# A change to a kernel

A Trainium2 kernel in raw Bass. Each change is traced through the code before it is run; then its result is given, and at the end why.

## The inputs

From the reference program:

~~~python
D_MODEL = 1024
BATCH = 1
SEQ = 1024
DEPTH = 1
POOL_WIDTH = D_MODEL // 2
POOL_GROUPS = 4
POOL_GROUP_DIM = POOL_WIDTH // POOL_GROUPS
POOL_WINDOWS = (2, 4, 8, 16)
N_HEADS = 8
HEAD_DIM = 64
ATTN_WIDTH = N_HEADS * HEAD_DIM
KV_DIM = HEAD_DIM
IDX_HEADS = 8
IDX_DIM = 64
TOPK_MAX = 256
ROPE_THETA = 500000.0
ROT_DIM = HEAD_DIM // 4
Q_BLOCK = 128
EPS = 1e-6
IN_SIZES = (
    POOL_WIDTH,
    POOL_WIDTH,
    ATTN_WIDTH,
    KV_DIM,
    KV_DIM,
    ATTN_WIDTH,
    IDX_HEADS * IDX_DIM,
    IDX_DIM,
    IDX_HEADS,
    D_MODEL,
    D_MODEL,
)
IN_WIDTH = 2 * POOL_WIDTH + 2 * ATTN_WIDTH + 2 * KV_DIM + IDX_HEADS * IDX_DIM + IDX_DIM + IDX_HEADS + 2 * D_MODEL
kernel_name = "hybrid_pool_dsa_gated_block"
_drawn_inputs = setup_inputs
def setup_inputs(seed: int = 0) -> dict:
    key = jax.random.key(seed)
    ks = jax.random.split(key, 16)
    f32 = jnp.float32
    x = jax.random.normal(ks[0], (BATCH, SEQ, D_MODEL), f32)
    c = jax.random.normal(ks[1], (BATCH, D_MODEL), f32)
    offsets = jax.random.randint(ks[2], (BATCH, 1), 0, 1024, dtype=jnp.int32)
    positions = offsets + jnp.arange(SEQ, dtype=jnp.int32)[None, :]
    w_ada = jax.random.normal(ks[3], (DEPTH, D_MODEL, 3 * D_MODEL), f32) * (0.5 * D_MODEL ** -0.5)
    b_ada = jax.random.normal(ks[4], (DEPTH, 3 * D_MODEL), f32) * 0.02
    norm_gain = 1.0 + 0.02 * jax.random.normal(ks[5], (DEPTH, D_MODEL), f32)
    w_in = jax.random.normal(ks[6], (DEPTH, D_MODEL, IN_WIDTH), f32) * D_MODEL ** -0.5
    w_pool_group = jax.random.normal(ks[7], (DEPTH, POOL_GROUPS, POOL_GROUP_DIM, POOL_GROUP_DIM), f32) * POOL_GROUP_DIM ** -0.5
    pool_scale = 1.0 + 0.02 * jax.random.normal(ks[8], (DEPTH, POOL_WIDTH), f32)
    q_norm_gain = 1.0 + 0.02 * jax.random.normal(ks[9], (DEPTH, HEAD_DIM), f32)
    k_norm_gain = 1.0 + 0.02 * jax.random.normal(ks[10], (DEPTH, HEAD_DIM), f32)
    w_branch_a = jax.random.normal(ks[11], (DEPTH, POOL_WIDTH, D_MODEL), f32) * POOL_WIDTH ** -0.5
    w_branch_b = jax.random.normal(ks[12], (DEPTH, ATTN_WIDTH, D_MODEL), f32) * ATTN_WIDTH ** -0.5
    w_out = jax.random.normal(ks[13], (DEPTH, D_MODEL, D_MODEL), f32) * D_MODEL ** -0.5
    return {"x": x, "c": c, "positions": positions, "w_ada": w_ada, "b_ada": b_ada,
            "norm_gain": norm_gain, "w_in": w_in, "w_pool_group": w_pool_group,
            "pool_scale": pool_scale, "q_norm_gain": q_norm_gain, "k_norm_gain": k_norm_gain,
            "w_branch_a": w_branch_a, "w_branch_b": w_branch_b, "w_out": w_out}
def setup_inputs(seed=0):
    import zlib
    import numpy as np
    out = dict(_drawn_inputs(seed))
    spreads = {}
    factors = {'b_ada': 6.435,
     'norm_gain': 8.0,
     'pool_scale': 8.0,
     'q_norm_gain': 8.0,
     'k_norm_gain': 8.0}
    for name, (base, spread) in spreads.items():
        noise = np.random.default_rng([zlib.crc32(name.encode()), seed]).standard_normal(out[name].shape)
        drawn = base * np.exp(spread * noise) if base else spread * noise
        out[name] = __import__('jax').numpy.asarray(drawn.astype(out[name].dtype))
    for name, factor in factors.items():
        out[name] = (out[name] * factor).astype(out[name].dtype)
    return out
~~~

## The kernel

This version passes the check below. Parts that the changes do not touch are left out, as marked.

~~~python
from contextlib import ExitStack
import numpy as np
import concourse.bass as bass
from concourse import mybir
F32, F32R, BF16, I32, U8 = (mybir.dt.float32, mybir.dt.float32r, mybir.dt.bfloat16, mybir.dt.int32, mybir.dt.uint8)
ACT, ALU, AX = mybir.ActivationFunctionType, mybir.AluOpType, mybir.AxisListType
P = 128
D = 1024
L = 1024
NT = L // P
KD = D // P
HALF = 512
H, HD = 8, 64
ROT = HD // 4
NF = ROT // 2
THETA = 500000.0
TOPK = min(256, L // 4)
FREE_BLOCKS = TOPK // P
NSEL = NT - FREE_BLOCKS
EPS = 1e-6
GROUPS = 4
KA = 512 // P
CW = 256
IDX_SCALE = float(H ** -0.5 * HD ** -0.5)
ATT_SCALE = float(HD ** -0.5)
MAGIC = 12582912.0
TWO_PI = (6.28125, 0.0019340515136718750, 1.2556416e-06)
# ... lines 28 to 31 left out
KR_KI, KR_WI, KR_K, KR_V, KR_W = 0, 64, 72, 136, 200
# ... lines 33 to 38 left out
def hybrid_layer(nc, x, c, positions, w_ada, b_ada, norm_gain, w_in, w_pool_group, pool_scale,
# ... lines 40 to 43 left out
    def cols(src, first, kt=KD):
# ... lines 45 to 65 left out
    for i in range(4):
        add(("wb", i), cols(w_branch_b, CW * i, KA))
# ... lines 68 to 73 stand in the diff
    for n, (ci, _) in enumerate(pieces):
# ... lines 75 to 90 left out
        Q_STEP[H * (b - 1) + 3], Q_STEP[H * (b - 1) + 5] = (b, 0), (b, 1)
# ... lines 92 to 101 stand in the diff
    for i in range(2):
        pp_uses += [("zb", i, t) for t in range(NT)]
# ... lines 104 to 114 left out
    PP_HT = len(pp_uses)
    pp_bank = [n % 2 for n in range(PP_HT)]
# ... lines 117 to 137 left out
    pp_at = {use: n for n, use in enumerate(pp_uses)}
    pp_prev, pp_done, pp_sig = [], [], []
    last_in, na, nv, full = {}, 0, 0, 0
    for n, use in enumerate(pp_uses):
# ... lines 142 to 144 left out
        by_dve = not by_act or use[0] == "yb"
# ... lines 146 to 151 stand in the diff
        name = [k for k, v in name_of.items() if v == ci][0]
# ... lines 153 to 178 left out
    pt_at, pt_done, na, nv = {}, [], 0, 0
    for n, (key, who) in enumerate(pt_uses):
        pt_at[key] = n
# ... lines 182 to 188 left out
    ps_at, ps_done, na, nv = {}, [], 0, 0
    for n, (key, who) in enumerate(ps_uses):
        ps_at[key] = n
        na += who == "a"
        nv += who == "v"
# ... lines 194 to 199 stand in the diff
        def sb(name, shape, dt=F32):
            return alloc(ctx, name, shape, dt)
        def sem(name):
            return ctx.enter_context(nc.semaphore(name))
        ident = sb("ident", [P, P])
        ident_b = sb("ident_b", [P, P], BF16)
        prefix = sb("prefix", [P, L], BF16)
        diag_bias = sb("diag_bias", [P, P], BF16)
        ident_r = sb("ident_r", [P, P], F32R)
        ones = sb("ones", [P, P])
        col = sb("col", [P, 28])
        pos_col = sb("pos_col", [P, NT])
        gains = sb("gains", [P, 2 * HD])
        c_col = sb("c_col", [P, KD])
        c_silu = sb("c_silu", [P, KD])
        shift = sb("shift", [P, 2 * KD])
        gmul = sb("gmul", [P, KD])
        rot_c = sb("rot_c", [P, NT, ROT])
        rot_s = sb("rot_s", [P, NT, ROT])
        ssx, rx, nx = sb("ssx", [P, NT]), sb("rx", [P, NT]), sb("nx", [P, NT])
        ssq, rq, nq = sb("ssq", [P, NT * H]), sb("rq", [P, NT * H]), sb("nq", [P, NT * H])
# ... lines 221 to 233 left out
        w_hi, w_lo = sb("w_hi", [P, 2, KD, CW], F32R), sb("w_lo", [P, 2, KD, CW], F32R)
        def zone(kib, *tenants):
# ... lines 236 to 239 left out
            sb(f"zone_{kib}".replace(".", "_"), [P, int(kib * 256)])
# ... lines 241 to 247 stand in the diff
                q_stk=alloc(s, "q_stk", [P, H, 2 * HD], F32R), qT=alloc(s, "qT", [P, 2, H, P], F32R),
                prob=alloc(s, "prob", [P, 3, L]),
# ... lines 250 to 257 left out
        (h_raw, wg_raw, col_rows, pos_i, pos_f, gain_row, angle, turns, reduced, trig), score, (y_row, prob_3) = zone(
            16.5, tenants_start,
# ... lines 260 to 266 stand in the diff
                kr = alloc(k, "kr", [P, NT, KR_W])
# ... lines 268 to 273 left out
            qi = alloc(s, "qi", [P, NSEL, H * HD])
# ... lines 275 to 312 left out
        (x_in, xT, ada_acc, kv_hi, kv_lo), ta, tc = zone(70.5, tenants_first, tenants_a, tenants_c)
        q_all, qi, kiT, qi_stk, qiT, kr, kst, rel, zb_out, q_sq = ta
# ... lines 315 to 319 left out
        pp = [ctx.enter_context(nc.psum_tensor(f"pp{i}", [P, 512], F32)) for i in range(2)]
        pt = [ctx.enter_context(nc.psum_tensor(f"pt{i}", [P, 512], F32)) for i in range(2)]
        ps = [ctx.enter_context(nc.psum_tensor(f"ps{i}", [P, 1024], F32)) for i in range(2)]
        q_dram = nc.dram_tensor("q_spill", [L, H * HD], F32).ap()
        zb_dram = nc.dram_tensor("zb_spill", [L, H * HD], F32).ap()
        sga_dram = nc.dram_tensor("sga_spill", [D, L], F32).ap()
        sgb_dram = nc.dram_tensor("sgb_spill", [D, L], F32).ap()
# ... lines 327 to 334 stand in the diff
        w_hi_done, w_lo_done = sem("w_hi_done"), sem("w_lo_done")
# ... lines 336 to 344 stand in the diff
        var_ready = sem("var_ready")
# ... lines 346 to 375 left out
        def wait_out(eng, n):
            if OUT_HOME[n] == "pt":
                eng.wait_ge(pt_full, pt_at[("out", n)] + 1)
                return pt[pt_at[("out", n)] % 2]
            if OUT_HOME[n] == "pp":
                eng.wait_ge(pp_full, pp_sig[pp_at[("out", n)]])
# ... lines 382 to 392 stand in the diff
            sp.dma_start(col_rows[0:8, :], norm_gain.rearrange("a (r p) -> (a r) p", p=P)).then_inc(cols_in, 16)
            sp.dma_start(col_rows[8:12, :], pool_scale.rearrange("a (r p) -> (a r) p", p=P)).then_inc(cols_in, 16)
            sp.dma_start(col_rows[12:28, :], b_ada[:, 0:2 * D].rearrange("a (r p) -> (a r) p", p=P)).then_inc(cols_in, 16)
            sp.dma_start(pos_i[:], positions.rearrange("a (r p) -> (a r) p", p=P)).then_inc(cols_in, 16)
            sp.dma_start(gain_row[:, 0:HD], q_norm_gain).then_inc(rows_in, 16)
            sp.dma_start(gain_row[:, HD:2 * HD], k_norm_gain).then_inc(rows_in, 16)
            ada = w_ada.rearrange("(p k) n -> p k n", k=KD)
            def load_piece(n):
                ci, p = pieces[n]
                if n >= RAW:
                    sp.wait_ge(w_lo_done, n - RAW + 1)
                for src, first, width, to in chunks[ci][1]:
                    view = src.rearrange("(k p) n -> p k n", p=P)
                    sp.dma_start(w_raw[:, n % RAW, :, to:to + width],
# ... lines 407 to 426 stand in the diff
                m, f = UNITS[u]
                r = (2 * i + m) * P
                if n >= 4:
                    sp.wait_ge(ma_out[n % 4], 16 * (n // 4))
# ... lines 431 to 450 left out
            def load_z(b):
                if b >= 2:
                    sp.wait_ge(y_done, 2 * (b - 1))
                sp.dma_start(z_row[:, b % 2, :], zb_dram[b * P:(b + 1) * P, :]).then_inc(z_in[b % 2], 16)
            def load_x_row(n):
                i, t = n // NT, n % NT
                if n >= 4:
# ... lines 458 to 464 stand in the diff
                load_sga(n)
            load_piece(nxt)
            sp.wait_ge(pp_full, PP_HT)
            sp.wait_ge(q_spilled, 16 * NT)
# ... lines 469 to 520 left out
        def split_home(n):
            ci, p = pieces[n]
            width = sum(w for _, _, w, _ in chunks[ci][1])
            if ci == name_of["kv"]:
                return kv_hi[:, 4 * p:4 * p + 4, :], kv_lo[:, 4 * p:4 * p + 4, :], w_raw[:, n % RAW, :, 0:width]
            return (w_hi[:, slot(ci), 4 * p:4 * p + 4, 0:width], w_lo[:, slot(ci), 4 * p:4 * p + 4, 0:width],
                    w_raw[:, n % RAW, :, 0:width])
        def split_piece_hi(act, n):
            hi, _, raw = split_home(n)
            act.wait_ge(raw_in[n % RAW], raw_ready[n])
            nc.scalar.activation(hi, raw, ACT.Copy).then_inc(w_hi_done, 1)
        def split_piece_lo(pool, n):
            hi, lo, raw = split_home(n)
            pool.wait_ge(w_hi_done, n + 1)
            nc.gpsimd.tensor_tensor(lo, raw, hi.bitcast(F32), ALU.subtract).then_inc(w_lo_done, 1)
# ... lines 536 to 551 left out
        MERGE_AFTER = {HEADS + 5: 0, HEADS + 6: 1}
# ... lines 553 to 559 stand in the diff
        @block.tensor
        def _(pe):
            def pp_claim(use):
                n = pp_at[use]
                if pp_prev[n] is not None:
                    wait_done(pe, pp_done[pp_prev[n]], pp_free_a, pp_free_v)
                return pp[pp_bank[n]]
# ... lines 567 to 571 left out
            def ps_claim(key):
                n = ps_at[key]
                if n >= 2:
                    wait_done(pe, ps_done[n - 2], ps_free_a, ps_free_v)
                return ps[n % 2]
            def product(o, a_hi, a_lo, b_hi, b_lo, first, last):
                nc.tensor.matmul(o, a_hi, b_hi, start=first, stop=False)
                nc.tensor.matmul(o, a_hi, b_lo, start=False, stop=False)
# ... lines 580 to 588 stand in the diff
                o = pp_claim(use)
                s, tok, ch = slot(ci), slice(f * HALF, (f + 1) * HALF), slice(m * P, (m + 1) * P)
# ... lines 591 to 593 left out
                last.then_inc(pp_full, 1)
            def yb_transposes(b):
                pe.wait_ge(y_done, 2 * b + 2)
                o = pt_claim(("yb", b)) if b >= YB_PT else pp_claim(("yb", b))
# ... lines 598 to 604 stand in the diff
            nc.tensor.transpose(o[:, 32:32 + NT], pos_f[:], ident[0:NT, 0:NT]).then_inc(pt_full, 1)
            pe.wait_ge(rows_in, 32)
            o = pt_claim("gains")
            nc.tensor.matmul(o[:, 0:2 * HD], ones[0:1, :], gain_row[:], start=True, stop=True).then_inc(pt_full, 1)
# ... lines 609 to 662 stand in the diff
                for k in range(KD):
                    if first and k % 4 == 0:
# ... lines 665 to 677 stand in the diff
# ... lines 678 to 707 left out
                rows_tile("qi", i, t)
# ... lines 709 to 890 left out
            for i in range(4):
                ci = name_of[("wo", i)]
                pe.wait_ge(w_lo_done, pieces_through[ci])
                for t in range(NT):
# ... lines 895 to 898 left out
                    tok = slice(t * P, (t + 1) * P)
# ... lines 900 to 904 left out
        def _(act):
            for t in range(NT // 2):
                act.dma_start(x_in[:, t, :], x[t * P:(t + 1) * P, :]).then_inc(x_tile_in[t], 16)
            act.wait_ge(consts, 1)
# ... lines 909 to 914 stand in the diff
            def square(t):
                act.wait_ge(x_tile_in[t], 16)
                junk_x = (h_raw if t >= NT // 2 else xT)[:, 0:2, :].rearrange("p a q -> p (a q)")
                nc.scalar.activation(junk_x, x_in[:, t, :], ACT.Square, accum_out=ssx[:, t:t + 1]).then_inc(ssx_done, 1)
                act.drain()
            def sqrt_half(f):
# ... lines 921 to 955 stand in the diff
            def pooled_round(g):
                act.wait_ge(ua_used, g + 1)
                nc.scalar.activation(yT_hi[:, g, :], win[:, 0, :], ACT.Copy).then_inc(pooled_hi, 1)
            def yb_hi(b):
                o = pt_take(("yb", b)) if b >= YB_PT else pp_take(("yb", b))
# ... lines 961 to 992 stand in the diff
            def q_tile(i, t):
                o = pp_take(("q", i, t))
                nc.scalar.activation(q_all[:, t, i * CW:(i + 1) * CW], o[:, 0:CW], ACT.Copy).then_inc(pp_free_a, 1)
# ... lines 996 to 1228 left out
        def _(pool):
# ... lines 1230 to 1243 left out
            gp.affine_select(out=diag_bias[:], in_=diag_bias[:], compare_op=ALU.is_ge, fill=NEG_BIAS, base=0,
                             pattern=[[-1, P]], channel_multiplier=1)
# ... lines 1246 to 1259 stand in the diff
            gp.tensor_tensor(wg_lo[:], wg_raw[:], wg_hi[:].bitcast(F32), ALU.subtract).then_inc(wg_lo_done, 1)
# ... lines 1261 to 1273 left out
            def ya_rest(n):
                g, f = n // 2, n % 2
                tok = slice(f * HALF, (f + 1) * HALF)
                pool.wait_ge(ya_hi, n + 1)
                nc.gpsimd.tensor_tensor(yT_lo[:, g, tok], z_silu[:, g % 2, tok], yT_hi[:, g, tok].bitcast(F32),
                                        ALU.subtract).then_inc(ya_lo, 1)
# ... lines 1280 to 1286 stand in the diff
                    qi_split_lo(FREE_BLOCKS)
# ... lines 1288 to 1294 left out
            def causal_scores(b):
                pool.wait_ge(block_scored, b - FREE_BLOCKS + 1)
                own = slice(score_at(b) + b * P, score_at(b) + (b + 1) * P)
# ... lines 1298 to 1430 left out
        def _(dve):
            v = nc.vector
            for k in range(31):
                v.memset(bit_i[:, k:k + 1], 1 << (30 - k))
# ... lines 1435 to 1552 stand in the diff
            v.tensor_copy(rot_c[:, :, NF:ROT], cos)
            v.tensor_scalar(rot_s[:, :, 0:NF], sin, -1.0, None, ALU.mult)
            v.tensor_copy(rot_s[:, :, NF:ROT], sin)
# ... lines 1556 to 1562 stand in the diff
            tmp_b = score[:, NT * ROT:2 * NT * ROT].rearrange("p (t r) -> p t r", r=ROT)
# ... lines 1564 to 1719 left out
                    dve.sem_inc(pt_free_v if OUT_HOME[n] == "pt" else pp_free_v, 1)
# ... lines 1721 to 1757 left out
                    v.tensor_tensor_reduce(prob[i % 4][:, 0:keys(b)], ps[ps_at[("S", i)] % 2][:, 0:keys(b)],
                                           bias[:, bias_at(b):bias_at(b + 1)], -ATT_SCALE, 3.0e38, ALU.add, ALU.min,
                                           neg_max[:, i % 4:i % 4 + 1]).then_inc(logit_done, 1)
# ... lines 1761 to 1803 left out
~~~

## The check

Each version is built for the chip and then run in the instruction-level simulator with its race detector on. The run must end, and the outputs must be finite and agree with the reference within bounds. A version can fail by a data race, a semaphore race, a deadlock, NaN or inf, wrong values, a read of memory that it has not written, or a refusal by the build. The simulator fills memory that was never written with NaN and refuses most reads of bytes that still belong to an earlier tile.

## Change 1, to the kernel above

~~~diff
--- before.py
+++ after.py
@@ -68,6 +68,7 @@
     for i in range(4):
         add(("wo", i), cols(w_out, CW * i))
     pieces = [(ci, p) for ci, (kt, _) in enumerate(chunks) for p in range(kt // 4)]
+    pieces[3], pieces[4] = pieces[4], pieces[3]
     pieces_through = [sum(k // 4 for k, _ in chunks[:ci + 1]) for ci in range(len(chunks))]
     RAW = 3
     raw_ready, got = [], [0] * RAW
@@ -92,10 +93,9 @@
     assert all(i >= max(H * b + 15, max(WA_STEP) + 1) for i, b in YB_STEP.items())
     assert len(YB_STEP) == NT and max(WA_STEP) < min(YB_STEP)
     pp_uses = []
-    EARLY = [(0, 2), (0, 3), (1, 2), (1, 3)]
+    EARLY = [2, 3]
     LATE = [(0, 4), (0, 5), (0, 6), (0, 7), (1, 4), (1, 5), (1, 6), (1, 7)]
-    pp_uses += [("kv", 0, 0), ("kv", 0, 1)] + [("qi", i, t) for i, t in EARLY]
-    pp_uses += [("kv", 0, 4), ("kv", 0, 5)] + [("qi", i, t) for i, t in LATE]
+    pp_uses += [("qi2", t) for t in EARLY] + [("qi", i, t) for i, t in LATE]
     Q_ORDER = [(0, 0), (0, 1), (1, 0), (1, 1)] + [(i, t) for t in range(2, NT) for i in range(2)]
     Q_FIRST = 4
     pp_uses += [("q", i, t) for i, t in Q_ORDER]
@@ -146,6 +146,8 @@
         na, nv, full = na + by_act, nv + by_dve, full + (use[0] != "pv")
         pp_done.append((na if by_act else 0, nv if by_dve else 0))
         pp_sig.append(full)
+    def qi_last(t):
+        return ("qi2", t) if t in EARLY else ("qi", 1, t)
     def slot(ci):
         return (ci - 1) % 2
     def chunk_done(ci):
@@ -194,6 +196,8 @@
         ps_done.append((na if who == "a" else 0, nv if who == "v" else 0))
     def ps_value(key):
         return ps_at[key] + 1
+    PAIRS = KD // 2
+    PE_ROWS = [[0, 1, 4, 5, 6], [0, 4, 5, 6], [4, 5], [4, 5]]
     with ExitStack() as ctx:
         def alloc(stack, name, shape, dt=F32):
             return stack.enter_context(nc.sbuf_tensor(name, shape, dt))
@@ -241,7 +245,7 @@
             return got
         ada_w, (hT_hi, hT_lo), att, (mT_hi, mT_lo) = zone(
             64,
-            lambda s: alloc(s, "ada_w", [P, KD, 2 * D]),
+            lambda s: (alloc(s, "ada_w0", [P, KD, L]), alloc(s, "ada_w1", [P, KD, L])),
             lambda s: (alloc(s, "hT_hi", [P, KD, L], F32R), alloc(s, "hT_lo", [P, KD, L], F32R)),
             lambda s: dict(
                 q_row=alloc(s, "q_row", [P, H * HD]), z_row=alloc(s, "z_row", [P, 2, H * HD]),
@@ -260,7 +264,7 @@
             lambda s: alloc(s, "score", [P, score_at(NT)]),
             lambda s: (alloc(s, "y_row", [P, Y_ROWS, H * HD]), alloc(s, "prob_3", [P, L])))
         def tenants_first(s):
-            return (alloc(s, "x_in", [P, NT, D]), alloc(s, "xT", [P, KD, HALF]), alloc(s, "ada_acc", [P, 2 * D]),
+            return (alloc(s, "x_in", [P, NT, D]), alloc(s, "xT", [P, KD, HALF]), alloc(s, "ada_acc", [P, 2, HALF]),
                     alloc(s, "kv_hi", [P, KD, KR_W], F32R), alloc(s, "kv_lo", [P, KD, KR_W], F32R))
         def tenants_a(s):
             with ExitStack() as k:
@@ -327,8 +331,7 @@
         ma_dram = nc.dram_tensor("ma_spill", [D, L], F32).ap()
         c_in, cols_in, rows_in, group_in = sem("c_in"), sem("cols_in"), sem("rows_in"), sem("group_in")
         x_tile_in = [sem(f"x_tile_in{t}") for t in range(NT)]
-        ada_in = [sem(f"ada_in{k}") for k in range(KD)]
-        ada_end = [sem(f"ada_end{i}") for i in range(4)]
+        ada_in = [[sem(f"ada_in{p}_{r}") for r in range(2)] for p in range(PAIRS)]
         raw_in = [sem(f"raw_in{i}") for i in range(RAW)]
         consts = sem("consts")
         dve_ready = sem("dve_ready")
@@ -336,9 +339,10 @@
         pp_full, pp_free_a, pp_free_v = sem("pp_full"), sem("pp_free_a"), sem("pp_free_v")
         pt_full, pt_free_a, pt_free_v = sem("pt_full"), sem("pt_free_a"), sem("pt_free_v")
         ps_full, ps_free_a, ps_free_v = sem("ps_full"), sem("ps_free_a"), sem("ps_free_v")
-        ada_sum = sem("ada_sum")
+        ada_sum, ada_used_p = sem("ada_sum"), sem("ada_used_p")
+        mod_full, mod_read, gmul_ready = sem("mod_full"), sem("mod_read"), sem("gmul_ready")
         c_silu_done, ssx_done, sqrt_done, trig_done = sem("c_silu_done"), sem("ssx_done"), sem("sqrt_done"), sem("trig_done")
-        xn_done, h_raw_done = sem("xn_done"), sem("h_raw_done")
+        xn_a, xn_v, h_raw_done = sem("xn_a"), sem("xn_v"), sem("h_raw_done")
         hT_hi_done, hT_lo_v, hT_lo_p = sem("hT_hi_done"), sem("hT_lo_v"), sem("hT_lo_p")
         wg_hi_done, wg_lo_done = sem("wg_hi_done"), sem("wg_lo_done")
         qi_roped, kst_ready = sem("qi_roped"), sem("kst_ready")
@@ -382,11 +386,10 @@
                 return pp[0]
             eng.wait_ge(out_full, n + 1)
             return ps[0][:, HALF:2 * HALF]
-        V_POS, V_COL, V_SIN = 1, 2, 3
-        V_MEAN, V_RSQRT = {0: 4, 1: 6}, {0: 5, 1: 7}
-        ADA_COLS = 2 * D // P
-        ADA_PE = 1
-        PARTS = ADA_PE + 1
+        V_POS, V_SIN = 1, 6
+        V_MEAN, V_RSQRT = {0: 2, 1: 4}, {0: 3, 1: 5}
+        def ada_rows(p):
+            return ada_w[p % 2][:, :, HALF:2 * HALF]
         @block.sync
         def _(sp):
             sp.dma_start(c_col[:], c.rearrange("a (p k) -> p (a k)", k=KD)).then_inc(c_in, 16)
@@ -407,20 +410,26 @@
                                  view[:, 4 * p:4 * p + 4, first:first + width]).then_inc(raw_in[n % RAW], 16)
             def load_x(t):
                 sp.dma_start(x_in[:, t, :], x[t * P:(t + 1) * P, :]).then_inc(x_tile_in[t], 16)
+            def load_ada(p):
+                if p >= 2:
+                    sp.wait_ge(ada_sum, p - 1)
+                    sp.wait_ge(ada_used_p, p - 1)
+                for r in range(2):
+                    for part in range(2):
+                        sp.dma_start(ada_rows(p)[:, 4 * r:4 * r + 4, part * CW:(part + 1) * CW],
+                                     ada[:, 4 * r:4 * r + 4, part * D + p * CW:part * D + (p + 1) * CW]).then_inc(ada_in[p][r], 16)
             load_piece(0)
             load_piece(1)
-            for k in range(KD - 1):
-                sp.dma_start(ada_w[:, k, :], ada[:, k, 0:2 * D]).then_inc(ada_in[k], 16)
-            for i in range(4):
-                ch = slice(i * HALF, (i + 1) * HALF)
-                sp.dma_start(ada_w[:, KD - 1, ch], ada[:, KD - 1, ch]).then_inc(ada_end[i], 16)
             load_piece(2)
-            load_x(4)
-            load_x(5)
+            load_ada(0)
             load_piece(3)
-            load_x(6)
-            load_x(7)
+            load_ada(1)
             load_piece(4)
+            load_ada(2)
+            load_piece(5)
+            load_ada(3)
+            for t in range(NT // 2, NT):
+                load_x(t)
             sp.dma_start(wg_raw[:], w_group.rearrange("g c d -> c g d")).then_inc(group_in, 16)
             def load_sga(n):
                 i, u = n // 4, n % 4
@@ -458,7 +467,7 @@
                     sp.wait_ge(o_row_done, n - 3)
                 sp.dma_start(x_row[:, n % 4, :], x[t * P:(t + 1) * P, i * CW:(i + 1) * CW]).then_inc(x_row_in[n % 4], 16)
             first_wa = pieces_through[name_of[("wa", 0)] - 1]
-            for n in range(5, first_wa + 4):
+            for n in range(6, first_wa + 4):
                 load_piece(n)
             nxt = first_wa + 4
             for n in range(3):
@@ -553,7 +562,6 @@
         assert sum(WB_AFTER.values()) == 3 * KA
         Q_STEPS = 2
         assert Q_STEPS * NSEL * H == (2 * NT - Q_FIRST) * KD
-        SPLIT_BY_V = 4
         NORM_IN = range(FREE_BLOCKS, FREE_BLOCKS + 4)
         NORM_TILE = {b: b - FREE_BLOCKS for b in NORM_IN}
         NORM_LATE = range(len(NORM_IN), NT)
@@ -580,9 +588,6 @@
                 return nc.tensor.matmul(o, a_lo, b_hi, start=False, stop=last)
             def rows_step(o, t, ci, k, width):
                 s, tok = slot(ci), slice(t * P, (t + 1) * P)
-                if ci == name_of["kv"]:
-                    return product(o[:, 0:KR_W], hT_hi[:, k, tok], hT_lo[:, k, tok], kv_hi[:, k, :], kv_lo[:, k, :],
-                                   k == 0, k == KD - 1)
                 return product(o[:, 0:width], hT_hi[:, k, tok], hT_lo[:, k, tok],
                                w_hi[:, s, k, 0:width], w_lo[:, s, k, 0:width], k == 0, k == KD - 1)
             def channels(use, ci, m, f, act_hi, act_lo, kt):
@@ -598,7 +603,11 @@
                 for j in range(4):
                     last = nc.tensor.transpose(o[:, j * P:(j + 1) * P], y_row[:, b % Y_ROWS, j * P:(j + 1) * P], ident[:])
                 last.then_inc(pt_full if b >= YB_PT else pp_full, 1)
+            def keep_warm(n):
+                for _ in range(n):
+                    nc.tensor.matmul(pp[1][:], ident_b[:], prefix[:, 0:512], start=True, stop=True)
             pe.wait_ge(consts, 1)
+            keep_warm(8)
             pe.wait_ge(dve_ready, V_POS)
             o = pt_claim("cols")
             nc.tensor.transpose(o[:, 0:28], col_rows[:], ident[0:28, 0:28])
@@ -609,54 +618,54 @@
             def h_transposes(n):
                 f, k = n // KD, n % KD
                 if k == 0:
-                    pe.wait_ge(xn_done, NT // 2 * (f + 1))
+                    pe.wait_ge(xn_a, NT // 4 * (f + 1))
+                    pe.wait_ge(xn_v, NT // 4 * (f + 1))
                 o = pt_claim(("h", n))
                 for j in range(4):
                     last = nc.tensor.transpose(o[:, j * P:(j + 1) * P], x_in[:, 4 * f + j, k * P:(k + 1) * P], ident[:])
                 last.then_inc(pt_full, 1)
             modulation = ps_claim("ada")
-            def keep_warm(n):
-                for _ in range(n):
-                    nc.tensor.matmul(pp[1][:], ident_b[:], prefix[:, 0:512], start=True, stop=True)
-            def ada_columns(k, first, end):
-                for j in range(first, end):
-                    nc.tensor.matmul(modulation[:, k * ADA_COLS + j:k * ADA_COLS + j + 1], ada_w[:, k, j * P:(j + 1) * P],
-                                     c_silu[:, k:k + 1], start=True, stop=True)
-            pe.wait_ge(c_silu_done, 1)
-            pe.wait_ge(ada_in[0], 16)
-            ada_columns(0, 0, ADA_COLS)
-            for n in range(KD):
-                h_transposes(n)
-            keep_warm(12)
-            for i in range(4):
-                pe.wait_ge(ada_sum, i + 1)
-                for j in range(4 * i, 4 * i + 4):
-                    last = nc.tensor.matmul(modulation[:, ADA_PE * ADA_COLS + j:ADA_PE * ADA_COLS + j + 1],
-                                            ada_acc[:, j * P:(j + 1) * P], ones[:, 0:1], start=True, stop=True)
-            last.then_inc(ps_full, 1)
-            keep_warm(4)
-            def kv_half(f):
-                ci = name_of["kv"]
-                o = [pp_claim(("kv", 0, 4 * f)), pp_claim(("kv", 0, 4 * f + 1))]
-                both = ps_claim(("kv2", f))
-                o += [both[:, 0:HALF], both[:, HALF:2 * HALF]]
-                for k in range(KD):
-                    if f == 0 and k % 4 == 0:
-                        pe.wait_ge(w_lo_done, k // 4 + 1)
-                    if f == 1 and k + 2 < KD:
-                        h_transposes(KD + k + 2)
-                    pe.wait_ge(hT_hi_done, KD * f + k + 1)
-                    if f == 0:
-                        pe.wait_ge(hT_lo_v, k + 1)
-                    elif k % 2 == 0:
-                        pe.wait_ge(hT_lo_v, KD + k // 2 + 1)
-                    else:
-                        pe.wait_ge(hT_lo_p, (k + 1) // 2)
+            def mod_column(p, j):
+                at = HALF * (p % 2) + j
+                return modulation[:, at:at + 1]
+            def ada_columns(p):
+                if p >= 2:
+                    pe.wait_ge(mod_read, p - 1)
+                for r in PE_ROWS[p]:
+                    pe.wait_ge(ada_in[p][r // 4], 32)
                     for j in range(4):
-                        last = rows_step(o[j], 4 * f + j, ci, k, KR_W)
-                        if k == KD - 1 and j < 2:
-                            last.then_inc(pp_full, 1)
-                last.then_inc(ps_full, 1)
+                        last = nc.tensor.matmul(mod_column(p, j), ada_rows(p)[:, r, j * P:(j + 1) * P], c_silu[:, r:r + 1],
+                                                start=(r == PE_ROWS[p][0] and j == 0), stop=False)
+                last.then_inc(ada_used_p, 1)
+            def ada_total(p):
+                pe.wait_ge(ada_sum, p + 1)
+                for j in range(4):
+                    last = nc.tensor.matmul(mod_column(p, j), ada_acc[:, p % 2, j * P:(j + 1) * P], ones[:, 0:1],
+                                            start=False, stop=(j == 3))
+                last.then_inc(mod_full, 1)
+            def kv_step(o, f, k):
+                pe.wait_ge(hT_hi_done, KD * f + k + 1)
+                if f == 0:
+                    pe.wait_ge(hT_lo_p, k + 1)
+                elif k % 2 == 0:
+                    pe.wait_ge(hT_lo_v, k // 2 + 1)
+                else:
+                    pe.wait_ge(hT_lo_p, KD + (k + 1) // 2)
+                for j in range(4):
+                    tok = slice((4 * f + j) * P, (4 * f + j + 1) * P)
+                    last = product(o[:, j * CW:j * CW + KR_W], hT_hi[:, k, tok], hT_lo[:, k, tok], kv_hi[:, k, :],
+                                   kv_lo[:, k, :], k == 0 and j % 2 == 0, k == KD - 1)
+                if k == KD - 1:
+                    last.then_inc(ps_full, 1)
+            def early_step(k):
+                pe.wait_ge(w_lo_done, 4 if k < 4 else 6)
+                for t in EARLY:
+                    o = pp_claim(("qi2", t)) if k == 0 else pp[pp_bank[pp_at[("qi2", t)]]]
+                    tok = slice(t * P, (t + 1) * P)
+                    last = product(o[:], hT_hi[:, k, tok], hT_lo[:, k, tok], w_hi[:, :, k, :], w_lo[:, :, k, :],
+                                   k == 0, k == KD - 1)
+                    if k == KD - 1:
+                        last.then_inc(pp_full, 1)
             def rows_tile(kind, i, t, first=False):
                 ci = name_of[(kind, i)]
                 o = pp_claim((kind, i, t))
@@ -665,13 +674,27 @@
                         pe.wait_ge(w_lo_done, pieces_through[ci - 1] + k // 4 + 1)
                     last = rows_step(o, t, ci, k, CW)
                 last.then_inc(pp_full, 1)
-            kv_half(0)
-            for i, t in EARLY:
-                rows_tile("qi", i, t, first=t == 2)
-                if (i, t) == (1, 2):
-                    h_transposes(KD)
-                    h_transposes(KD + 1)
-            kv_half(1)
+            ada_columns(0)
+            h_transposes(0)
+            h_transposes(1)
+            ada_total(0)
+            both = ps_claim(("kv2", 0))
+            for p in range(PAIRS):
+                pe.wait_ge(w_lo_done, 1 if p < PAIRS // 2 else 2)
+                kv_step(both, 0, 2 * p)
+                kv_step(both, 0, 2 * p + 1)
+                h_transposes(2 * p + 2)
+                h_transposes(2 * p + 3)
+                if p + 1 < PAIRS:
+                    ada_columns(p + 1)
+                    ada_total(p + 1)
+                early_step(2 * p)
+                early_step(2 * p + 1)
+            both = ps_claim(("kv2", 1))
+            for k in range(KD):
+                if k + 2 < KD:
+                    h_transposes(KD + k + 2)
+                kv_step(both, 1, k)
             def key_transposes(kind, s, f):
                 pe.wait_ge(kst_ready, 1 if kind == "ki" else 2)
                 o = pt_claim((kind, s, f))
@@ -909,6 +932,7 @@
             nc.scalar.activation(ident_r[:], ident[:], ACT.Copy)
             act.wait_ge(c_in, 16)
             nc.scalar.activation(c_silu[:], c_col[:], ACT.Silu).then_inc(c_silu_done, 1)
+            nc.scalar.activation(nq[:, 0:1], ones[:, 0:1], ACT.Sqrt)
             def pt_take(key):
                 act.wait_ge(pt_full, pt_at[key] + 1)
                 return pt[pt_at[key] % 2]
@@ -921,35 +945,37 @@
                 act.wait_ge(dve_ready, V_MEAN[f])
                 nc.scalar.activation(rx[:, 4 * f:4 * f + 4], ssx[:, 4 * f:4 * f + 4], ACT.Sqrt).then_inc(sqrt_done, 1)
             def scale(t):
-                nc.scalar.activation(x_in[:, t, :], x_in[:, t, :], ACT.Copy, scale=rx[:, t:t + 1]).then_inc(xn_done, 1)
+                nc.scalar.activation(x_in[:, t, :], x_in[:, t, :], ACT.Copy, scale=rx[:, t:t + 1]).then_inc(xn_a, 1)
             square(0)
             square(1)
+            sqrt_half(0)
             split_piece_hi(act, 0)
-            square(2)
             split_piece_hi(act, 1)
-            square(3)
-            act.wait_ge(dve_ready, V_SIN)
-            nc.scalar.activation(trig[:], reduced[:], ACT.Sin).then_inc(trig_done, 1)
-            sqrt_half(0)
             act.wait_ge(dve_ready, V_RSQRT[0])
-            for t in range(NT // 2):
-                scale(t)
-            for n in range(KD):
-                o = pt_take(("h", n))
-                nc.scalar.activation(xT[:, n, :], o[:], ACT.Copy).then_inc(pt_free_a, 1)
+            scale(0)
+            scale(1)
+            split_piece_hi(act, 2)
+            split_piece_hi(act, 3)
             def ht_hi(n):
                 f, k = n // KD, n % KD
-                act.wait_ge(h_raw_done, n + 1)
+                if f == 0:
+                    o = pt_take(("h", n))
+                    act.wait_ge(gmul_ready, k // 2 + 1)
+                    nc.scalar.activation(xT[:, k, :], o[:], ACT.Identity, scale=gmul[:, k:k + 1],
+                                         bias=shift[:, k:k + 1]).then_inc(pt_free_a, 1)
+                    act.wait_ge(pt_free_a, pt_done[pt_at[("h", n)]][0])
+                else:
+                    act.wait_ge(h_raw_done, k + 1)
                 nc.scalar.activation(hT_hi[:, k, f * HALF:(f + 1) * HALF], h_raw[:, n % 4, :] if f else xT[:, k, :],
                                      ACT.Copy).then_inc(hT_hi_done, 1)
-            SQUARE_AFTER = {1: 4, 2: 5, 4: 6, 6: 7}
-            for n in range(KD):
-                ht_hi(n)
-                if n in SQUARE_AFTER:
-                    square(SQUARE_AFTER[n])
-                if n == 5:
-                    split_piece_hi(act, 2)
-            split_piece_hi(act, 3)
+            for p in range(PAIRS):
+                ht_hi(2 * p)
+                ht_hi(2 * p + 1)
+                if p < 2:
+                    split_piece_hi(act, 4 + p)
+                if p == 2:
+                    square(4)
+                    square(5)
             def pp_take(use):
                 act.wait_ge(pp_full, pp_sig[pp_at[use]])
                 return pp[pp_bank[pp_at[use]]]
@@ -961,32 +987,27 @@
                 nc.scalar.activation(yT_hi[:, :, b * P:(b + 1) * P], o[:].rearrange("p (k q) -> p k q", q=P),
                                      ACT.Copy).then_inc(pt_free_a if b >= YB_PT else pp_free_a, 1)
             def kv_tiles(f):
-                for t in range(4 * f, 4 * f + 2):
-                    o = pp_take(("kv", 0, t))
-                    nc.scalar.activation(kr[:, t, :], o[:, 0:KR_W], ACT.Copy).then_inc(pp_free_a, 1)
                 act.wait_ge(ps_full, ps_value(("kv2", f)))
-                o = ps[ps_at[("kv2", f)] % 2][:].rearrange("p (t w) -> p t w", t=2)
-                nc.scalar.activation(kr[:, 4 * f + 2:4 * f + 4, :], o[:, :, 0:KR_W], ACT.Copy).then_inc(ps_free_a, 1)
+                o = ps[ps_at[("kv2", f)] % 2][:].rearrange("p (t w) -> p t w", w=CW)
+                nc.scalar.activation(kr[:, 4 * f:4 * f + 4, :], o[:, :, 0:KR_W], ACT.Copy).then_inc(ps_free_a, 1)
             def qi_tile(i, t):
                 o = pp_take(("qi", i, t))
                 nc.scalar.activation(qi[:, t - FREE_BLOCKS, i * CW:(i + 1) * CW], o[:, 0:CW],
                                      ACT.Copy).then_inc(pp_free_a, 1)
-            kv_tiles(0)
             sqrt_half(1)
-            split_piece_hi(act, 4)
-            split_piece_hi(act, 5)
-            qi_tile(0, 2)
             act.wait_ge(dve_ready, V_RSQRT[1])
             scale(4)
             scale(5)
-            qi_tile(0, 3)
-            scale(6)
-            scale(7)
-            qi_tile(1, 2)
+            kv_tiles(0)
             ht_hi(KD)
-            qi_tile(1, 3)
-            for n in range(KD + 1, 2 * KD):
+            ht_hi(KD + 1)
+            for t in EARLY:
+                o = pp_take(("qi2", t))
+                nc.scalar.activation(qi[:, t - FREE_BLOCKS, :], o[:], ACT.Copy).then_inc(pp_free_a, 1)
+            for n in range(KD + 2, 2 * KD):
                 ht_hi(n)
+            act.wait_ge(dve_ready, V_SIN)
+            nc.scalar.activation(trig[:], reduced[:], ACT.Sin).then_inc(trig_done, 1)
             act.wait_ge(group_in, 16)
             nc.scalar.activation(wg_hi[:], wg_raw[:], ACT.Copy).then_inc(wg_hi_done, 1)
             kv_tiles(1)
@@ -1246,14 +1267,19 @@
             pool.drain()
             gp.memset(rope_a[:], 0.0).then_inc(consts, 1)
             def ht_lo(n):
-                k = n - KD
+                f, k = n // KD, n % KD
                 pool.wait_ge(hT_hi_done, n + 1)
-                tok = slice(HALF, 2 * HALF)
-                gp.tensor_tensor(hT_lo[:, k, tok], h_raw[:, n % 4, :], hT_hi[:, k, tok].bitcast(F32),
+                tok = slice(f * HALF, (f + 1) * HALF)
+                gp.tensor_tensor(hT_lo[:, k, tok], h_raw[:, n % 4, :] if f else xT[:, k, :], hT_hi[:, k, tok].bitcast(F32),
                                  ALU.subtract).then_inc(hT_lo_p, 1)
-            pool.wait_ge(dve_ready, V_RSQRT[1])
-            for n in range(SPLIT_BY_V, 6):
+            for n in range(3):
                 split_piece_lo(pool, n)
+            for p in range(PAIRS):
+                ht_lo(2 * p)
+                ht_lo(2 * p + 1)
+                if p < 2:
+                    pool.wait_ge(w_lo_done, 4 + p)
+                    split_piece_lo(pool, 4 + p)
             for n in range(KD + 1, 2 * KD, 2):
                 ht_lo(n)
             pool.wait_ge(wg_hi_done, 1)
@@ -1280,7 +1306,7 @@
             pool.wait_ge(trig_done, 2)
             for n in range(NSEL):
                 t = n + FREE_BLOCKS
-                pool.wait_ge(pp_free_a, pp_at[("qi", 1, t)] + 1)
+                pool.wait_ge(pp_free_a, pp_at[qi_last(t)] + 1)
                 rope(qi[:, n, :].rearrange("p (h d) -> p h d", d=HD), t).then_inc(qi_roped, 1)
                 pool.wait_ge(qi_roped, n + 1)
                 if n == 1:
@@ -1435,118 +1461,138 @@
                 v.memset(bit_f[:, k:k + 1], float(1 << (30 - k)))
             v.memset(bit_i[:, 31:32], 0)
             v.memset(bit_f[:, 31:32], 0.0)
+            def square(t):
+                dve.wait_ge(x_tile_in[t], 16)
+                v.tensor_tensor_reduce(ada_acc[:].rearrange("p a q -> p (a q)"), x_in[:, t, :], x_in[:, t, :], 1.0, 0.0,
+                                       ALU.mult, ALU.add, ssx[:, t:t + 1])
+                dve.drain()
+            def mean_half(f):
+                ts = slice(4 * f, 4 * f + 4)
+                dve.wait_ge(ssx_done, NT // 4 * (f + 1))
+                v.tensor_scalar(ssx[:, ts], ssx[:, ts], 1.0 / D, EPS, ALU.mult, ALU.add).then_inc(dve_ready, 1)
+            def rsqrt_step(y, mean, tmp):
+                v.reciprocal(y, y)
+                dve.drain()
+                v.tensor_tensor(tmp, y, y, ALU.mult)
+                dve.drain()
+                v.tensor_tensor(tmp, tmp, mean, ALU.mult)
+                dve.drain()
+                v.tensor_scalar(tmp, tmp, -0.5, 1.5, ALU.mult, ALU.add)
+                dve.drain()
+                v.tensor_tensor(y, y, tmp, ALU.mult)
+                dve.drain()
+            def rsqrt_half(f):
+                ts = slice(4 * f, 4 * f + 4)
+                dve.wait_ge(sqrt_done, 2 if f else 1)
+                rsqrt_step(rx[:, ts], ssx[:, ts], nx[:, ts])
+                v.tensor_copy(nx[:, ts], rx[:, ts]).then_inc(dve_ready, 1)
+            def scale(t):
+                v.tensor_scalar(x_in[:, t, :], x_in[:, t, :], rx[:, t:t + 1], None, ALU.mult).then_inc(xn_v, 1)
+            def split_piece_v(n):
+                hi, lo, raw = split_home(n)
+                dve.wait_ge(w_hi_done, n + 1)
+                dve.wait_ge(w_lo_done, n)
+                v.tensor_tensor(lo, raw, hi.bitcast(F32), ALU.subtract).then_inc(w_lo_done, 1)
+            def ada_fold(p):
+                acc, rows = ada_acc[:, p % 2, :], ada_rows(p)
+                own = [r for r in range(KD) if r not in PE_ROWS[p]]
+                for r in own:
+                    dve.wait_ge(ada_in[p][r // 4], 32)
+                    if r == own[0]:
+                        ins = v.tensor_scalar(acc, rows[:, r, :], c_silu[:, r:r + 1], None, ALU.mult)
+                    else:
+                        ins = v.scalar_tensor_tensor(acc, rows[:, r, :], c_silu[:, r:r + 1], acc, ALU.mult, ALU.add)
+                    if r != own[-1]:
+                        dve.drain()
+                ins.then_inc(ada_sum, 1)
+            def ada_finish(p):
+                dve.wait_ge(mod_full, p + 1)
+                at, ks = HALF * (p % 2), slice(2 * p, 2 * p + 2)
+                ins = v.tensor_tensor(shift[:].rearrange("p (s k) -> p s k", s=2)[:, :, ks],
+                                      ps[0][:, at:at + 4].rearrange("p (s k) -> p s k", s=2),
+                                      col[:, 12:28].rearrange("p (s k) -> p s k", s=2)[:, :, ks], ALU.add)
+                ins.then_inc(mod_read, 1)
+                dve.drain()
+                v.tensor_tensor(gmul[:, ks], shift[:, KD + 2 * p:KD + 2 * p + 2], col[:, ks], ALU.mult).then_inc(gmul_ready, 1)
+            square(2)
+            square(3)
             dve.wait_ge(cols_in, 64)
             v.tensor_copy(pos_f[:], pos_i[:]).then_inc(dve_ready, 1)
+            mean_half(0)
             dve.wait_ge(pt_full, pt_at["cols"] + 1)
             v.tensor_copy(col[:], pt[0][:, 0:28])
             v.tensor_copy(pos_col[:], pt[0][:, 32:32 + NT]).then_inc(pt_free_v, 1)
             dve.wait_ge(pt_full, pt_at["gains"] + 1)
             v.tensor_copy(gains[:], pt[1][:, 0:2 * HD]).then_inc(pt_free_v, 1)
-            dve.drain()
-            v.tensor_scalar(nx[:], pos_col[:], 0.0, None, ALU.add).then_inc(dve_ready, 1)
-            for k in range(NF):
-                v.tensor_scalar(angle[:, :, k], pos_col[:], float(np.float32(THETA ** (-2.0 * k / ROT))), None, ALU.mult)
-            dve.drain()
-            ang = angle[:].rearrange("p t f -> p (t f)")
-            v.tensor_scalar(turns[:, 0, :], ang, float(1 / (2 * np.pi)), MAGIC, ALU.mult, ALU.add)
-            v.tensor_scalar(turns[:, 1, :], ang, float(1 / (2 * np.pi)), 0.25, ALU.mult, ALU.add)
-            dve.drain()
-            v.tensor_scalar(turns[:, 1, :], turns[:, 1, :], MAGIC, None, ALU.add)
-            dve.drain()
-            v.tensor_scalar(turns[:], turns[:], MAGIC, None, ALU.subtract)
-            dve.drain()
-            for s in range(2):
-                v.scalar_tensor_tensor(reduced[:, s, :], turns[:, s, :], -TWO_PI[0], ang, ALU.mult, ALU.add)
-            for part in TWO_PI[1:]:
-                dve.drain()
-                v.scalar_tensor_tensor(reduced[:], turns[:], -part, reduced[:], ALU.mult, ALU.add)
-            dve.drain()
-            v.tensor_scalar(reduced[:, 1, :], reduced[:, 1, :], float(np.pi / 2), None, ALU.add)
-            dve.drain()
-            v.tensor_scalar(reduced[:], reduced[:], 3.1415925, -3.1415925, ALU.min, ALU.max).then_inc(dve_ready, 1)
-            def rsqrt_step(y, mean, tmp):
-                v.reciprocal(y, y)
-                dve.drain()
-                v.tensor_tensor(tmp, y, y, ALU.mult)
-                dve.drain()
-                v.tensor_tensor(tmp, tmp, mean, ALU.mult)
-                dve.drain()
-                v.tensor_scalar(tmp, tmp, -0.5, 1.5, ALU.mult, ALU.add)
-                dve.drain()
-                v.tensor_tensor(y, y, tmp, ALU.mult)
-                dve.drain()
-            def ada_product(k, cols=slice(0, 2 * D)):
-                c = c_silu[:, k:k + 1]
-                if k == ADA_PE:
-                    return v.tensor_scalar(ada_acc[:, cols], ada_w[:, k, cols], c, None, ALU.mult)
-                dve.drain()
-                return v.scalar_tensor_tensor(ada_acc[:, cols], ada_w[:, k, cols], c, ada_acc[:, cols], ALU.mult, ALU.add)
+            rsqrt_half(0)
+            scale(2)
+            scale(3)
+            v.tensor_scalar(col[:, 12 + KD:28], col[:, 12 + KD:28], 1.0, None, ALU.add)
             dve.wait_ge(c_silu_done, 1)
-            def mean_half(f):
-                ts = slice(4 * f, 4 * f + 4)
-                dve.wait_ge(ssx_done, NT if f else NT // 2)
-                v.tensor_scalar(ssx[:, ts], ssx[:, ts], 1.0 / D, EPS, ALU.mult, ALU.add).then_inc(dve_ready, 1)
-            def rsqrt_half(f):
-                ts = slice(4 * f, 4 * f + 4)
-                dve.wait_ge(sqrt_done, 2 if f else 1)
-                rsqrt_step(rx[:, ts], ssx[:, ts], nx[:, ts])
-                v.tensor_copy(nx[:, ts], rx[:, ts]).then_inc(dve_ready, 1)
-            def split_piece_v(n):
-                hi, lo, raw = split_home(n)
-                dve.wait_ge(w_hi_done, n + 1)
-                v.tensor_tensor(lo, raw, hi.bitcast(F32), ALU.subtract).then_inc(w_lo_done, 1)
-            split_piece_v(0)
-            split_piece_v(1)
-            mean_half(0)
-            rsqrt_half(0)
-            for k in range(ADA_PE, KD - 1):
-                dve.wait_ge(ada_in[k], 16)
-                ada_product(k)
-            v.tensor_scalar(col[:, 12 + KD:28], col[:, 12 + KD:28], 1.0, None, ALU.add)
-            for i in range(4):
-                dve.wait_ge(ada_end[i], 16)
-                ada_product(KD - 1, slice(i * HALF, (i + 1) * HALF)).then_inc(ada_sum, 1)
-            dve.wait_ge(ps_full, 1)
-            v.tensor_reduce(shift[:], ps[0][:, 0:PARTS * ADA_COLS].rearrange("p (i j) -> p j i", i=PARTS), AX.X,
-                            ALU.add).then_inc(ps_free_v, 1)
-            dve.drain()
-            v.tensor_tensor(shift[:], shift[:], col[:, 12:28], ALU.add)
-            dve.drain()
-            v.tensor_tensor(gmul[:], shift[:, KD:2 * KD], col[:, 0:KD], ALU.mult)
-            dve.drain()
-            def ht_lo(j):
-                f, k = j // KD, j % KD
-                tok = slice(f * HALF, (f + 1) * HALF)
-                dve.wait_ge(hT_hi_done, j + 1)
-                v.tensor_tensor(hT_lo[:, k, tok], h_raw[:, j % 4, :] if f else xT[:, k, :], hT_hi[:, k, tok].bitcast(F32),
-                                ALU.subtract).then_inc(hT_lo_v, 1)
-            for k in range(KD + 1):
-                if k < KD:
-                    if k == 0:
-                        dve.wait_ge(pt_free_a, pt_done[pt_at[("h", KD - 1)]][0])
-                    v.tensor_scalar(xT[:, k, :], xT[:, k, :], gmul[:, k:k + 1], shift[:, k:k + 1],
-                                    ALU.mult, ALU.add).then_inc(h_raw_done, 1)
-                if k:
-                    ht_lo(k - 1)
-                if k == KD - 1:
-                    split_piece_v(2)
+            ada_fold(0)
+            ada_finish(0)
             split_piece_v(3)
+            for p in range(1, PAIRS):
+                ada_fold(p)
+                ada_finish(p)
+            dve.wait_ge(mod_read, PAIRS)
+            dve.sem_inc(ps_free_v, 1)
+            square(6)
+            square(7)
             mean_half(1)
             rsqrt_half(1)
-            for n in range(KD, 2 * KD):
-                k = n % KD
+            scale(6)
+            scale(7)
+            def trig_angles():
+                for k in range(NF):
+                    v.tensor_scalar(angle[:, :, k], pos_col[:], float(np.float32(THETA ** (-2.0 * k / ROT))), None, ALU.mult)
+                dve.drain()
+            ang = angle[:].rearrange("p t f -> p (t f)")
+            def trig_turns():
+                v.tensor_scalar(turns[:, 0, :], ang, float(1 / (2 * np.pi)), MAGIC, ALU.mult, ALU.add)
+                v.tensor_scalar(turns[:, 1, :], ang, float(1 / (2 * np.pi)), 0.25, ALU.mult, ALU.add)
+                dve.drain()
+                v.tensor_scalar(turns[:, 1, :], turns[:, 1, :], MAGIC, None, ALU.add)
+                dve.drain()
+                v.tensor_scalar(turns[:], turns[:], MAGIC, None, ALU.subtract)
+                dve.drain()
+            def trig_reduce():
+                for s in range(2):
+                    v.scalar_tensor_tensor(reduced[:, s, :], turns[:, s, :], -TWO_PI[0], ang, ALU.mult, ALU.add)
+                for part in TWO_PI[1:]:
+                    dve.drain()
+                    v.scalar_tensor_tensor(reduced[:], turns[:], -part, reduced[:], ALU.mult, ALU.add)
+                dve.drain()
+            def trig_clip():
+                v.tensor_scalar(reduced[:, 1, :], reduced[:, 1, :], float(np.pi / 2), None, ALU.add)
+                dve.drain()
+                v.tensor_scalar(reduced[:], reduced[:], 3.1415925, -3.1415925, ALU.min, ALU.max).then_inc(dve_ready, 1)
+            def ht_lo(k):
+                tok = slice(HALF, 2 * HALF)
+                dve.wait_ge(hT_hi_done, KD + k + 1)
+                v.tensor_tensor(hT_lo[:, k, tok], h_raw[:, k % 4, :], hT_hi[:, k, tok].bitcast(F32),
+                                ALU.subtract).then_inc(hT_lo_v, 1)
+            trig_angles()
+            for k in range(KD):
+                n = KD + k
                 dve.wait_ge(pt_full, pt_at[("h", n)] + 1)
-                if n >= KD + 4:
-                    if n % 2 == 0:
-                        dve.wait_ge(hT_lo_v, KD + (n - KD - 4) // 2 + 1)
+                if k >= 4:
+                    if k % 2 == 0:
+                        dve.wait_ge(hT_lo_v, (k - 4) // 2 + 1)
                     else:
-                        dve.wait_ge(hT_lo_p, (n - KD - 5) // 2 + 1)
-                v.tensor_scalar(h_raw[:, n % 4, :], pt[pt_at[("h", n)] % 2][:], gmul[:, k:k + 1], shift[:, k:k + 1],
+                        dve.wait_ge(hT_lo_p, KD + (k - 5) // 2 + 1)
+                v.tensor_scalar(h_raw[:, k % 4, :], pt[pt_at[("h", n)] % 2][:], gmul[:, k:k + 1], shift[:, k:k + 1],
                                 ALU.mult, ALU.add).then_inc(h_raw_done, 1)
-                dve.wait_ge(h_raw_done, n + 1)
+                dve.wait_ge(h_raw_done, k + 1)
                 dve.sem_inc(pt_free_v, 1)
-                if n % 2 == 0:
-                    ht_lo(n)
+                if k % 2 == 0:
+                    ht_lo(k)
+                if k == 1:
+                    trig_turns()
+                if k == 3:
+                    trig_reduce()
+                if k == 5:
+                    trig_clip()
             dve.wait_ge(trig_done, 1)
             sin, cos = (trig[:, s, :].rearrange("p (t f) -> p t f", f=NF) for s in range(2))
             v.tensor_copy(rot_c[:, :, 0:NF], cos)
@@ -1556,7 +1602,6 @@
             dve.drain()
             v.tensor_copy(nq[:, 0:1], rx[:, 0:1]).then_inc(trig_done, 1)
             dve.wait_ge(wg_lo_done, 1)
-            dve.wait_ge(pp_free_a, pp_at[("kv", 0, 5)] + 1)
             dve.wait_ge(ps_free_a, ps_done[ps_at[("kv2", 1)]][0])
             ki, kk, vv = kr[:, :, KR_KI:KR_KI + HD], kr[:, :, KR_K:KR_K + HD], kr[:, :, KR_V:KR_V + HD]
             tmp_a = score[:, 0:NT * ROT].rearrange("p (t r) -> p t r", r=ROT)
~~~

### Trace

1. Diff, in order.
- `pieces[3]` and `pieces[4]` swap.
- `pp_uses` drops the `kv` uses; EARLY becomes two full-width `("qi2", t)` uses.
- `qi_last`, `PAIRS` and `PE_ROWS` are new.
- `ada_w` splits into two halves; `ada_acc` shrinks to [P, 2, 512], moving `kv_hi`/`kv_lo` down 4 KiB.
- Semaphores: `ada_in` becomes a 4x2 grid; `ada_used_p`, `mod_full`, `mod_read`, `gmul_ready`, `xn_a`, `xn_v` are new; `ada_end` and `xn_done` go.
- `dve_ready` values are renumbered; SP loads are reordered.
- PE: `kv_half` and the old ada block go; `ada_columns`, `ada_total`, `kv_step`, `early_step` arrive.
- ACT, Pool and DVE: squares, scales, splits and `ht_lo` are redistributed; trig moves later.

2. Piece order. kv gives n=0,1, qi0 gives 2,3, qi1 gives 4,5; after the swap n=3 is (qi1, 0) and n=4 is (qi0, 1). `early_step` waits `4 if k < 4 else 6`, so for k=0..3 both first halves are split, and for k=4..7 both second halves. Pool splits lo of 0, 1, 2; DVE splits 3 after `dve.wait_ge(w_lo_done, n)` with n=3; Pool waits 4 and 5 before pieces 4 and 5. Each increment of `w_lo_done` is ordered after the one before. Closed.

3. Does the SP queue block? `load_piece(3)` waits `w_lo_done` 1, piece 4 waits 2, `load_ada(2)` waits `ada_sum` 1 and `ada_used_p` 1, piece 5 waits 3, `load_ada(3)` waits 2 and 2. All come from work on pieces 0..2 and pairs 0, 1, whose loads stand ahead. x tiles 4..7 follow. No cycle.

4. `dve_ready` counts: pos 1, `mean_half(0)` 2, `rsqrt_half(0)` 3, `mean_half(1)` 4, `rsqrt_half(1)` 5, `trig_clip` 6. These match V_POS=1, V_MEAN 2/4, V_RSQRT 3/5, V_SIN=6. `mean_half` waits `ssx_done` 2 and 4 for ACT's two squares per half, while DVE's own two end in a drain. Agrees.

5. Does `ada_rows` collide with hT? `ada_w0` and `ada_w1` are 32 KiB each, lying where `hT_hi` and `hT_lo` lie. The rows use columns 512:1024; the f=0 writes use tokens 0:512. The f=1 writes follow `rsqrt_half(1)`, which DVE issues after `ada_finish(3)`, itself behind `mod_full` 4. Disjoint, then ordered.

6. Modulation accumulation. `mod_column` puts pair p in bank p%2 of `ps[0]`, at 0 or 512. Only the first row's j=0 matmul has `start`, so columns 1..3 find their bits clear and overwrite; later rows add, as the Trainium skill's PSUM page states of matmuls without `first_mm`. Pair 2 reuses bank 0 after `pe.wait_ge(mod_read, p - 1)` = 1; pair 3 waits 2. DVE reads pair p only after `mod_full` p+1, when PE works in the other bank. `kv_step` starts at j=0 and j=2, one per bank of 512 columns. Sound.

7. `ada_acc`: DVE's square(2), (3) junk is drained before `ada_fold(0)`. Pair 2 overwrites half 0 after `ada_finish(0)` waited for `ada_total(0)`. square(6) follows `ada_finish(3)`, and ACT writes `kr` only after V_RSQRT[1], issued later on DVE than square(7). Whether some tenant of the left-out part of `tenants_a` meets `kv_hi` in its new place is decided by lines left out.

8. The first PE trips. `ada_columns(0)`, h(0), h(1) and `ada_total(0)` lead to `mod_full` 1, `gmul_ready` 1, then `ht_hi(0)`, `ht_hi(1)` and Pool's `ht_lo`, so `kv_step(both, 0, 0)` gets `hT_hi_done` 1 and `hT_lo_p` 1. For p=1: h(2), h(3) were claimed after ACT freed h(0), h(1); `gmul_ready` 2 comes from pair 1, folded in trip 0. For p=3: `kv_step(both, 0, 6)` and 7 run, then h(8), h(9) wait `xn_a` 4 and `xn_v` 4, given by ACT scale(4), (5) and DVE scale(6), (7). These stand ahead of `kv_tiles(0)` on ACT. Trip 3 completes.

9. Are the counts of `ps_full` still those the readers expect? The reader is `act.wait_ge(ps_full, ps_value(("kv2", f)))`, and `ps_value` is unchanged: `return ps_at[key] + 1`. PE calls `ps_claim("ada")`, which looks up `ps_at["ada"]`, so that use is still in the list; the old code's `dve.wait_ge(ps_full, 1)` with a read of `ps[0]` fits index 0. So ("kv2", 0) has index at least 1, and its value is at least 2.

10. Who gives those increments? Before, the ada total ended in `last.then_inc(ps_full, 1)` (count 1) and `kv_half(0)` gave count 2. Now `ada_total` ends in `last.then_inc(mod_full, 1)` and `ada_columns` in `ada_used_p`. The only new `ps_full` increment is in `kv_step` under `if k == KD - 1`. After `kv_step(both, 0, 7)` the semaphore holds 1. DVE's `dve.sem_inc(ps_free_v, 1)` restores the free count only, not the full count.

11. Can anything raise it to 2 while ACT stands in `kv_tiles(0)`? The next increment on PE is at `kv_step(both, 1, 7)`. That trip starts with `kv_step(both, 1, 0)`, which waits `hT_hi_done` >= KD*1+0+1 = 9. ACT has given 8 by then, and the ninth comes from `ht_hi(KD)`, issued after `kv_tiles(0)` in ACT's stream. `ps_claim(("kv2", 1))` passes on `ps_free_v` 1, h(10) waits for h(8) to be freed by DVE, which can happen, and PE then stands at 9. ACT waits for `ps_full` 2, PE for `hT_hi_done` 9. DVE fills `h_raw` and stops at `hT_hi_done` 9 in `ht_lo(0)`; Pool stops at 10 in `ht_lo(KD + 1)`. Nothing later in any of these streams can run.

12. Remaining places. `qi_last(t)` gives ("qi2", t) for t=2,3 and feeds Pool's wait, a moved key only. The by-act rule for "qi2" lies in lines left out. `early_step` fills `o[:]` from two slots of 256 columns, 512 in all, one bank, a legal size.

13. Weighing. The unseen zone layout is only possible trouble. The missing `ps_full` increment is certain on every schedule: ACT waits for 2 where 1 is all that can come, and PE waits on ACT. The forecast is a hang, with the early trips completing cleanly before it.

Verdict before the run: it deadlocks (chance of passing: 4 in 100).

### Result

The version failed with a data race.

~~~text
RaceCondition: Single-core race (core 0)
READ(c_silu) without proper synchronization with prior op WRITE(c_silu) which is Activation instruction #6, but this READ is only synchronized with Activation instructions through #0.
Prior Instruction I-6297 : ACT Activation wait:S[c_in]>=16 out=[dt.float32@c_silu_set:[[8, 128], [1, 8]]] in=[dt.float32@c_col_set:[[8, 128], [1, 8]], 0, 1, 0] func=ActivationFunctionType.Silu  update:S[c_silu_done]++1
Current Instruction I-417 :  PE Matmult wait:S[ada_in0_0]>=32 out=[dt.float32@ps0_set:[[1024, 128], [1, 1]]] in=[dt.float32@c_silu_set:[[8, 128], [1, 1]], dt.float32@ada_w0_set+512:[[8192, 128], [1, 128]]] start_tensor_calc=True stop_tensor_calc=False tile_size=(128, 128) tile_position=(0, 0) 
~~~

## Trying a fix

The message sets PE's matmul I-417, reading `c_silu` behind only `ada_in0_0` >= 32, against ACT's Silu I-6297, Activation instruction #6; PE is synchronized with ACT only through #0. The old block had `pe.wait_ge(c_silu_done, 1)` before its first matmul; the change deleted it, and `ada_columns` waits only for rows. DVE keeps its own wait, but PE meets `ada_sum` only afterwards. PE needs that wait once, before `ada_columns(0)`; program order covers later pairs. The deleted block also held a `ps_full` increment. Steps 9 to 11 hold: `kv_tiles(0)` waits for 2 and only 1 can come. One `ada_total` matmul must give it back, since lowering `ps_value` could upset left-out readers. The final matmul already carries `mod_full`, so an earlier one of pair 3 serves.

~~~diff
--- before.py
+++ after.py
@@ -643,4 +643,6 @@
                     last = nc.tensor.matmul(mod_column(p, j), ada_acc[:, p % 2, j * P:(j + 1) * P], ones[:, 0:1],
                                             start=False, stop=(j == 3))
+                    if p == PAIRS - 1 and j == 0:
+                        last.then_inc(ps_full, 1)
                 last.then_inc(mod_full, 1)
             def kv_step(o, f, k):
@@ -675,4 +677,5 @@
                     last = rows_step(o, t, ci, k, CW)
                 last.then_inc(pp_full, 1)
+            pe.wait_ge(c_silu_done, 1)
             ada_columns(0)
             h_transposes(0)
~~~

The wait orders every PE read of `c_silu` behind the Silu, which waits only for `c_in` and, earlier in ACT's stream, for `consts`, so no cycle arises. The returned increment makes `ps_full` 1 before `kv_step(both, 0, 7)` makes it 2; no printed line waits for 1, and both come from PE in order. Remaining risk lies in left-out lines: the zone sizes around the moved `kv_hi`, and the by-act rule for "qi2". A third fault hidden so far is possible, but passing is more likely. Chance of passing: 66 in 100.

The patched version stopped with an error in the simulator.

~~~text
RuntimeError: I-695: start=False matmul into ps1 outside an open accumulation group in that PSUM bank (none started, already stopped, or the data belongs to another group): missing start=True?
~~~

### A second try, on top of the first

The run shows the first fault gone: the `c_silu` race no longer stops the check, and another fault that it hid now shows. I-695 is a `start=False` matmul into `ps1`, the bank pair that `kv_step(both, 0, k)` fills. With `CW` = 256, j=0 and j=1 share one bank of 512 columns, j=2 and j=3 the next. The change opens one group per bank, `k == 0 and j % 2 == 0`, but closes it under `k == KD - 1` for every j. At k=7 the j=0 product stops the group; the j=1 product then begins with `start=False` in a closed bank. The stop must stand on the bank's last product, j odd. A second start at j=1 would clear j=0's written-bits. `ada_total` already stops only at j=3.

~~~diff
--- before.py
+++ after.py
@@ -657,5 +657,5 @@
                     tok = slice((4 * f + j) * P, (4 * f + j + 1) * P)
                     last = product(o[:, j * CW:j * CW + KR_W], hT_hi[:, k, tok], hT_lo[:, k, tok], kv_hi[:, k, :],
-                                   kv_lo[:, k, :], k == 0 and j % 2 == 0, k == KD - 1)
+                                   kv_lo[:, k, :], k == 0 and j % 2 == 0, k == KD - 1 and j % 2 == 1)
                 if k == KD - 1:
                     last.then_inc(ps_full, 1)
~~~

Each bank now has one start, at k=0 with j even, and one stop, at k=7 with j odd; the same function serves both halves, so `kv_step(both, 1, 7)` is mended too. `ps_full` still rises on j=3, after both groups have closed. No sum or count changes. The returned `ps_full` increment has yet to be proved by `kv_tiles(0)`, and the by-act rule for "qi2" and the moved zone tenants rest on left-out lines. Chance of passing: 70 in 100.

The patched version passed the check.

The pass confirms the three patched places together: the two reported faults no longer stop the check (the patched version was not run on a chip). The wait orders a real read; the need for the `ps_full` hunk rests on the printed arithmetic. From pair 2 on `ada_columns` waits for `mod_read` as well as for rows, which does nothing for the reads of pair 0. No part of the change is given up. "must give it back" is too strong: a lower `ps_value` would also fit the printed `kv_tiles(0)`, and the harm to left-out readers was a guess.

## Why change 1 failed

The deciding rule, from the message, is that a cross-engine read needs a wait reaching its producer. Before the change the wait on `c_silu_done` stood ahead of the old `ada_columns(0, 0, ADA_COLS)`, whose matmuls were the old printed PE reads of `c_silu`.

The second run gives another rule: for matmuls called as in this kernel, the simulator takes a `start=False` matmul only in a bank whose group is open, so products that share one start share one stop, on the last of them. The old `kv_half` gave each tile its own bank.

A chip is exposed to the race: the Trainium skill's overview says engines run in parallel, ordered only by semaphores, and calls unsynchronized access to one memory a real hazard. The ada loads of pair 0 may in practice finish after Silu, but nothing forces that. The stop is different: the skill's PSUM page reports no observable effect of `last_mm` on hardware, so the second try's hunk only satisfies the simulator's check and leaves the sums on a chip as they were.

The trace in hindsight. Step 6 followed the modulation matmuls for PSUM and `has_written` and closed with "Sound", never asking who orders the operand `c_silu[:, r:r + 1]`; it also looked only at the starts of `kv_step`, and the first try's run shows that the stops fail too. Step 8 started PE's first trip with `ada_columns(0)` and listed no wait for it. Its "Trip 3 completes" was false too: in the simulator `kv_step(both, 0, 7)` is refused at j=1, where the j=0 product has already closed the bank. Step 1 named `ada_columns` but not the wait lost with the removed block.

The `ps_full` shortage of steps 9 to 11 is a further fault by the printed arithmetic; no run reached it, since the race stopped the first run and the first try returned the increment. Step 13's "certain on every schedule" did not make it first: the race and the closed bank both come ahead of that hang, so the forecast of "the early trips completing cleanly" was false.

To carry over. When a change replaces a block on one engine, list every wait deleted with it and, for each operand the new block reads that another engine or a load writes, find the wait on that same engine that reaches its writer, directly or through other engines. A wait held by another engine serves only for reads that come after this engine has waited for something that the other engine signals after its own wait, as `ada_sum` does here for pairs 1 to 3 but not for pair 0; a wait on another operand's load serves only if that load is itself ordered after the writer. Where products come to share a PSUM bank, check the stops as well as the starts.
